# A change to a kernel

A Trainium2 kernel in Tile for eight cores. Each change is traced through the code before it is run; then its result is given, and at the end why.

## The inputs

From the reference program:

~~~python
D_MODEL = 1024
BATCH = 1
SEQ = 1024
DEPTH = 1
DEC_BATCH = 1
DEC_SEQ = 256
PAST_LEN = 128
F32 = jnp.float32
N_MIXERS = 4
EXPAND = 2
E_WIDTH = EXPAND * D_MODEL
NORM_EPS = 1e-6
CHUNK = 64
HG_DK = 128
HG_HEADS = E_WIDTH // HG_DK
HG_DV = E_WIDTH // HG_HEADS
HY_EMB = 33
HY_BANDS = (HY_EMB - 1) // 2
HY_FH = 64
HY_INNER = 2
HY_SHORT = 3
HY_FAST_DECAY = 0.3
HY_SLOW_DECAY = 1.5
HY_TARGET = 1e-2
HY_FILTER_SCALE = 0.05
RT_HEADS = 4
RT_QK = D_MODEL
RT_DK = RT_QK // RT_HEADS
RT_DV = E_WIDTH // RT_HEADS
RT_ROPE_BASE = 10000.0
LRU_CONV = 4
LRU_BLOCKS = 16
LRU_BS = E_WIDTH // LRU_BLOCKS
LRU_C = 8.0
N_HG = len(range(0, DEPTH, N_MIXERS))
N_HY = len(range(1, DEPTH, N_MIXERS))
N_RT = len(range(2, DEPTH, N_MIXERS))
N_LRU = len(range(3, DEPTH, N_MIXERS))
kernel_name = 'hybrid_bidir_interleaved_encoder'
~~~

The reference program's inputs, by name, type and shape, before any split over the cores:

~~~text
x_prompt: bfloat16 [1, 1024, 1024]
x_sample: bfloat16 [1, 256, 1024]
c_prompt: bfloat16 [1, 1024]
c_sample: bfloat16 [1, 1024]
ada_w: bfloat16 [1, 1024, 3072]
ada_b: bfloat16 [1, 3072]
norm_g: bfloat16 [1, 1024]
final_g: bfloat16 [1024]
hg_lb: bfloat16 [2, 2048]
hg_w_in: bfloat16 [1, 1024, 10240]
hg_norm_g: bfloat16 [1, 128]
hg_w_out: bfloat16 [1, 2048, 1024]
hy_w_in: bfloat16 [0, 1024, 8192]
hy_b_in: bfloat16 [0, 8192]
hy_conv_w: bfloat16 [0, 3, 6144]
hy_conv_b: bfloat16 [0, 6144]
hy_f_w1: bfloat16 [0, 33, 64]
hy_f_b1: bfloat16 [0, 64]
hy_f_w2: bfloat16 [0, 2, 64, 64]
hy_f_b2: bfloat16 [0, 2, 64]
hy_f_wout: bfloat16 [0, 64, 4096]
hy_f_freq: bfloat16 [0, 64]
hy_skip: bfloat16 [0, 2048]
hy_w_out: bfloat16 [0, 2048, 1024]
rt_w_in: bfloat16 [0, 1024, 6144]
rt_gn_g: bfloat16 [0, 2048]
rt_w_out: bfloat16 [0, 2048, 1024]
lru_w_in: bfloat16 [0, 1024, 4096]
lru_conv_w: bfloat16 [0, 4, 2048]
lru_conv_b: bfloat16 [0, 2048]
lru_gate_w: bfloat16 [0, 2, 2, 16, 128, 128]
lru_gate_b: bfloat16 [0, 2, 2, 2048]
lru_lambda: bfloat16 [0, 2, 2048]
lru_w_out: bfloat16 [0, 2048, 1024]
~~~

## The kernel

This version passes the check below. Parts that the changes do not touch are left out, as marked.

~~~python
from contextlib import ExitStack
import numpy as np
import ml_dtypes
import concourse.bass as bass
import concourse.tile as tile
from concourse import mybir
from concourse.libnrt import TRN2_NUM_CORES_PER_NODE, ArmIdentity, PhysicalAddress, get_dma_mask_from_physical
from concourse.kernels.custom_comms.mesh import tile_mesh_allgather_device, tile_mesh_alltoall_device
F32 = mybir.dt.float32
BF16 = mybir.dt.bfloat16
U16 = mybir.dt.uint16
ACT = mybir.ActivationFunctionType
ALU = mybir.AluOpType
ALL8 = ("core_a", "core_b", "hbm")
GROUPS = [list(range(8))]
D = 1024
NTOK = 1280
NBLK = 10
NCH = 20
KT = 8
QSCALE = 2.0 ** -6
ONESV = 2.0 ** 12 / 128.0
EPS = 1e-6
TGS = [(0, 256), (256, 256), (512, 512), (1024, 256)]
WGS = [(0, 512, (0, 1)), (512, 512, (2,)), (1024, 256, (3,))]
TG_OF = [0, 0, 1, 1, 2, 2, 2, 2, 3, 3]
SQ_ENG = "avavavavav"
SET_E = "natural_log_exp_and_others"
SET_S = "sigmoid_and_others"
def input_shard_spec():
    return {
        "ada_w": (None, None, ALL8),
        "ada_b": (None, ALL8),
        "hg_lb": (None, ALL8),
    }
def weave(main, side, start=0, every=1):
    side = list(side)
    for i, m in enumerate(main):
        m()
        if i >= start:
            for _ in range(every):
                if side:
                    side.pop(0)()
    for s in side:
        s()
def kernel(tc: tile.TileContext, ins: dict, outs: list) -> None:
# ... lines 47 to 59 left out
    with ExitStack() as es:
        pool = lambda name, bufs, **kw: es.enter_context(tc.tile_pool(name=name, bufs=bufs, **kw))
        cst = pool("cst", 1)
        wk = pool("wk", 2)
        wp = pool("wp", 1)
        psA = pool("psA", 3, space=bass.MemoryType.PSUM)
        psS = pool("psS", 2, space=bass.MemoryType.PSUM)
        psU = pool("psU", 2, space=bass.MemoryType.PSUM)
        psO = pool("psO", 1, space=bass.MemoryType.PSUM)
        es.enter_context(tc.manual_schedule(engines={mybir.EngineType.PE, mybir.EngineType.Activation, mybir.EngineType.DVE}))
        nc.scalar.preload_act_table_set(SET_E)
        sgp = pool("sgp", 1)
        early_es = ExitStack()
        ep = early_es.enter_context(tc.tile_pool(name="early", bufs=1))
        cT = cst.tile([128, 2, 8], BF16, name="cT")
        nc.sync.dma_start(out=cT[:, 0, :], in_=ins["c_prompt"][0, :].rearrange("(p k) -> p k", p=128))
        nc.sync.dma_start(out=cT[:, 1, :], in_=ins["c_sample"][0, :].rearrange("(p k) -> p k", p=128))
        adaw = ep.tile([128, 8, 384], BF16, name="adaw")
        nc.sync.dma_start(out=adaw[:], in_=ins["ada_w"][0].rearrange("(p k) c -> p k c", p=128))
        ident = cst.tile([128, 128], BF16, name="ident")
        nc.sync.dma_start(out=ident[:], in_=ident_d[:, :])
        vecs = cst.tile([128, 128], BF16, name="vecs")
# ... lines 82 to 86 left out
        xt = [ep.tile([128, D], BF16, name=f"x{b}") for b in range(NBLK)]
        wseg = {}
        def load_x(b0, b1):
            for b in range(b0, b1):
                src = xp[0, b * 128:(b + 1) * 128, :] if b < 8 else xs[0, (b - 8) * 128:(b - 7) * 128, :]
                nc.sync.dma_start(out=xt[b][:], in_=src)
        def load_w(sname, seg):
            w = wp.tile([128, 8, 256], BF16, name=f"w_{sname}", tag=f"w_{sname}")
            nc.sync.dma_start(
                out=w[:],
                in_=w_in[0][:, bass.ds(pid * 256 + seg * 2048, 256)].rearrange("(k p) c -> p k c", p=128),
            )
            wseg[sname] = w
# ... lines 100 to 107 left out
        mask = cst.tile([128, 2, 128], U16, name="mask")
        nc.sync.dma_start(out=mask[:], in_=mask_d[:, :, :])
        sel = cst.tile([128, 128], F32, name="sel")
        nc.sync.dma_start(out=sel[:], in_=sel_d[:, :])
        wo_v = w_out[0].rearrange("(r h p) c -> p h r c", h=2, p=128)
        wo0 = cst.tile([128, 8, D], BF16, name="wo0")
        for i in range(2):
            nc.sync.dma_start(out=wo0[:, 4 * i:4 * i + 4, :], in_=wo_v[:, 0, 4 * i:4 * i + 4, :])
        epst = cst.tile([128, 1], F32, name="epst")
        nc.vector.memset(epst[:], EPS)
        ce = cst.tile([128, 16], F32, name="ce")
# ... lines 119 to 121 left out
        cs = cst.tile([128, 2, 8], BF16, name="cs")
        nc.vector.tensor_tensor(cs[:].rearrange("p a b -> p (a b)"), ce[:], cT[:].rearrange("p a b -> p (a b)"), ALU.mult)
        aps = psS.tile([128, 8], F32, name="aps", tag="s")
# ... lines 125 to 128 left out
        vps = psS.tile([128, 128], BF16, name="vps", tag="s")
        nc.tensor.transpose(vps[:], vecs[:], ident[:])
        vv = cst.tile([128, 16], F32, name="vv")
        nc.vector.tensor_copy(vv[:], vps[:, 0:16])
        adam = cst.tile([128, 3, 2], F32, name="adam")
        nc.vector.tensor_tensor(adam[:], aps[:, 0:6].rearrange("p (a b) -> p a b", b=2),
                                vv[:, 8:11].unsqueeze(2).to_broadcast([128, 3, 2]), ALU.add)
        modr = cst.tile([128, 8, 6], F32, name="modr")
        tile_mesh_allgather_device(tc, modr[:], adam[:].rearrange("p a b -> p (a b)"), "R p f -> S p R f", replica_groups=GROUPS)
        mod = modr[:].rearrange("p r (j s) -> p (r j) s", s=2)
        amul = cst.tile([128, 8, 2], F32, name="amul")
        shf = cst.tile([128, 8, 2], F32, name="shf")
        def modulation():
            nc.vector.scalar_tensor_tensor(amul[:], mod[:, 8:16, :], 1.0, vv[:, 0:8].unsqueeze(2).to_broadcast([128, 8, 2]),
                                           ALU.add, ALU.mult)
            nc.vector.tensor_copy(shf[:], mod[:, 0:8, :])
        lbt = cst.tile([128, 4, 2], F32, name="lbt")
        lb = cst.tile([128, 2], F32, name="lb")
        oml = cst.tile([128, 2], F32, name="oml")
        noml = cst.tile([128, 2], F32, name="noml")
        ngs = cst.tile([128, 1], F32, name="ngs")
        mx, e0, e1, sm = (lbt[:, i, :] for i in range(4))
        def lower_bound_exp():
            l0, l1 = vv[:, 11:13], vv[:, 13:15]
            nc.vector.tensor_tensor(mx, l0, l1, ALU.max)
            nc.vector.tensor_tensor(e0, l0, mx, ALU.subtract)
            nc.vector.tensor_tensor(e1, l1, mx, ALU.subtract)
            nc.scalar.activation(lbt[:, 1:3, :], lbt[:, 1:3, :], ACT.Exp)
        def lower_bound():
            nc.vector.tensor_tensor(sm, e0, e1, ALU.add)
            nc.vector.reciprocal(sm, sm)
            nc.vector.tensor_tensor(lb[:], e0, sm, ALU.mult)
            nc.vector.tensor_tensor(oml[:], e1, sm, ALU.mult)
            nc.vector.tensor_scalar(noml[:], oml[:], -1.0, None, ALU.mult)
            nc.vector.tensor_scalar(ngs[:], vv[:, 15:16], 1.0 / QSCALE, None, ALU.mult)
        ps_rot = [(psA, "a"), (psS, "s"), (psU, "u"), (psO, "o")]
        rot = [0, 0, 0, 1, 1, 2, 2, 3]
        hT = [cst.tile([128, 8, n], BF16, name=f"hT{gi}") for gi, (t0, n) in enumerate(TGS)]
        dgs = {}
        ss = cst.tile([128, NBLK], F32, name="ss")
        def square(b):
            junk = ep.tile([128, D], BF16, name="junk", tag="junk", bufs=3)
            if SQ_ENG[b] == "a":
                nc.scalar.activation(junk[:], xt[b][:], ACT.Square, accum_out=ss[:, b:b + 1])
            else:
                eng = nc.vector if SQ_ENG[b] == "v" else nc.gpsimd
                eng.scalar_tensor_tensor(junk[:], xt[b][:], 1.0, xt[b][:], ALU.mult, ALU.mult, accum_out=ss[:, b:b + 1])
        mhalf = cst.tile([128, 8], F32, name="mhalf")
        nc.gpsimd.memset(mhalf[:], -0.5)
        def rstd(b0, b1, on_pool=False):
            r = ss[:, b0:b1]
            if on_pool:
                nc.gpsimd.tensor_scalar(r, r, 1.0 / D, EPS, ALU.mult, ALU.add)
                nc.gpsimd.tensor_tensor(r, r, mhalf[:, 0:b1 - b0], ALU.pow)
            else:
                nc.scalar.activation(r, r, ACT.Ln, scale=1.0 / D, bias=epst[:])
                nc.scalar.activation(r, r, ACT.Exp, scale=-0.5)
            for b in range(b0, b1):
                dg = ep.tile([128, 128], BF16, name="dg", tag="dg", bufs=10)
                nc.vector.tensor_scalar(dg[:], ident[:], ss[:, b:b + 1], None, ALU.mult)
                dgs[b] = dg
        xcnt = [0]
        def xT_group(gi, k, wide):
            t0, n = TGS[gi]
            nb = n // 128
            sq = 0 if gi < 3 else 1
            if wide:
                pp, tg = ps_rot[rot[xcnt[0] % 8]]
            else:
                pp, tg = ps_rot[(1, 1, 2, 2, 3)[xcnt[0] % 5]]
            ps = pp.tile([128, 512], F32, name="xps", tag=tg)
            xcnt[0] += 1
            for j in range(nb):
                nc.tensor.matmul(ps[:, 128 * j:128 * j + 128], lhsT=xt[t0 // 128 + j][:, 128 * k:128 * k + 128],
                                 rhs=dgs[t0 // 128 + j][:], start=True, stop=True)
            if k % 2 == 0:
                nc.scalar.activation(hT[gi][:, k, :], ps[:, 0:n], ACT.Identity, scale=amul[:, k, sq:sq + 1], bias=shf[:, k, sq:sq + 1])
            else:
                nc.vector.tensor_scalar(hT[gi][:, k, :], ps[:, 0:n], amul[:, k, sq:sq + 1], shf[:, k, sq:sq + 1], ALU.mult, ALU.add)
# ... lines 208 to 218 left out
        ones = cst.tile([128, 128], BF16, name="ones")
        nc.gpsimd.memset(ones[:], ONESV)
        rmask = cst.tile([128, 640], BF16, name="rmask")
        nc.gpsimd.memset(rmask[:], 1.0)
        nc.gpsimd.memset(rmask[:].rearrange("p (c j) -> p c j", j=32)[:, :, 0:1], 0.0)
        sgs = {(h, d): sgp.tile([128, NTOK], F32, name=f"sg{h}{d}", tag=f"sg{h}{d}") for h in range(2) for d in range(2)}
        def proj_mm(w, c0, gi):
            n = TGS[gi][1]
            ps = psA.tile([128, 512], F32, name="ps", tag="a")
            for k in range(8):
                nc.tensor.matmul(ps[:, 0:n], lhsT=w[:, k, c0:c0 + 128], rhs=hT[gi][:, k, :], start=(k == 0), stop=(k == 7))
            return ps[:, 0:n]
        def p_f(h, d, gi):
            t0, n = TGS[gi]
            ps = proj_mm(wseg["ff" if d == 0 else "fb"], 128 * h, gi)
            nc.scalar.activation(sgs[h, d][:, t0:t0 + n], ps, ACT.Sigmoid)
        def proj_wide(w, c0, wi):
            ps = psA.tile([128, 512], F32, name="ps", tag="a")
            for gi in WGS[wi][2]:
                o0, n = TGS[gi][0] - WGS[wi][0], TGS[gi][1]
                for k in range(8):
                    nc.tensor.matmul(ps[:, o0:o0 + n], lhsT=w[:, k, c0:c0 + 128], rhs=hT[gi][:, k, :], start=(k == 0), stop=(k == 7))
            return ps[:, 0:WGS[wi][1]]
        qs = {}
        def p_q(h, wi):
            t0, n, _ = WGS[wi]
            if h not in qs:
                qs[h] = sgp.tile([128, NTOK], BF16, name="qs", tag="qs")
            ps = proj_wide(wseg["q"], 128 * h, wi)
            sg = wk.tile([128, 512], F32, name="sgt", tag="sgt")
            nc.scalar.activation(sg[:, 0:n], ps, ACT.Sigmoid)
            nc.vector.scalar_tensor_tensor(qs[h][:, t0:t0 + n], ps, QSCALE, sg[:, 0:n], ALU.mult, ALU.mult)
        zr = {}
        def p_z(h, wi):
            t0, n, _ = WGS[wi]
            if h not in zr:
                zr[h] = sgp.tile([128, NTOK], F32, name=f"zr{h}", tag=f"sg0{h}")
            ps = proj_wide(wseg["z"], 128 * h, wi)
            nc.scalar.activation(zr[h][:, t0:t0 + n], ps, ACT.Copy)
        kks = {}
        def mk_kk(h, d):
            kk = sgp.tile([128, NTOK], BF16, name=f"kk{d}", tag=f"kk{d}")
            nc.scalar.activation(kk[:], sgs[h, d][:], ACT.Identity, scale=noml[:, h:h + 1], bias=oml[:, h:h + 1])
            kks[h, d] = kk
        gb = cst.tile([128, D], BF16, name="gb")
        gbs = cst.tile([128, 256], BF16, name="gbs")
        gate16 = cst.tile([128, 2, 8], BF16, name="gate16")
        gT = cst.tile([16, 128], BF16, name="gT")
        gdram = nc.dram_tensor("gate_rows", [2, 8, 128], BF16, kind="Internal")
        def gate_rows():
            nc.vector.tensor_copy(gate16[:], mod[:, 16:24, :].rearrange("p k s -> p s k"))
            gps = psS.tile([16, 128], BF16, name="gps", tag="s")
            nc.tensor.transpose(gps[:], gate16[:].rearrange("p s k -> p (s k)"), ident[:])
            nc.vector.tensor_copy(gT[:], gps[:])
            nc.sync.dma_start(out=gdram[:, :, :].rearrange("s k p -> (s k) p"), in_=gT[:])
            nc.sync.dma_start(out=gb[:], in_=gdram[0, :, :].rearrange("k p -> (k p)").partition_broadcast(128))
            for j in range(4):
                nc.sync.dma_start(out=gbs[32 * j:32 * j + 32, :],
                                  in_=gdram[1, 2 * j:2 * j + 2, :].rearrange("k p -> (k p)").partition_broadcast(32))
        nc.scalar.preload_act_table_set(SET_S)
        P = lambda fn, *a: (lambda: fn(*a))
        p_f(0, 0, 0)
        p_f(1, 0, 0)
        for k in range(8):
            xT_group(1, k, False)
        p_f(0, 1, 0)
        p_f(1, 1, 0)
        for b in range(4, 10):
            square(b)
        rstd(4, 8, True)
        rstd(8, 10, True)
        weave([P(p_f, 0, 0, 1), P(p_f, 1, 0, 1), P(p_f, 0, 1, 1), P(p_f, 1, 1, 1)],
              [P(xT_group, 2, k, False) for k in range(8)], 0, 2)
        weave([P(p_f, 0, 0, 2), P(p_f, 0, 1, 2), P(p_q, 0, 0)],
              [P(xT_group, 3, k, False) for k in range(8)], 0, 3)
        for d in range(2):
            p_f(0, d, 3)
            mk_kk(0, d)
        p_q(0, 1)
        p_q(0, 2)
        gate_rows()
        early_es.close()
        main_es = ExitStack()
        hd = main_es.enter_context(tc.tile_pool(name="hd", bufs=1, reuse_waits="tile"))
        vfull = hd.tile([128, NBLK, 256], BF16, name="vfull")
        Pb, kx, gX = [[], []], [], []
        for d in range(2):
            for h in range(2):
                p = hd.tile([128, NBLK, 128], BF16, name=f"P{h}{d}")
                nc.gpsimd.memset(p[:], 0.0)
                Pb[h].append(p)
            p = hd.tile([128, NTOK], BF16, name=f"kx{d}")
            nc.gpsimd.memset(p[:], 0.0)
            kx.append(p)
            p = hd.tile([128, NCH, 32], F32, name=f"gX{d}")
            nc.gpsimd.memset(p[:, :, 31:32] if d == 0 else p[:, :, 0:1], 0.0)
            gX.append(p)
        def p_v(b2):
            ps = psA.tile([128, 512], F32, name="ps", tag="a")
            for bb in range(2):
                b = 2 * b2 + bb
                gi = TG_OF[b]
                tl = b * 128 - TGS[gi][0]
                for k in range(8):
                    nc.tensor.matmul(ps[:, 256 * bb:256 * bb + 256], lhsT=hT[gi][:, k, tl:tl + 128], rhs=wseg["v"][:, k, :],
                                     start=(k == 0), stop=(k == 7))
            nc.scalar.activation(vfull[:, 2 * b2:2 * b2 + 2, :].rearrange("p b c -> p (b c)"), ps[:], ACT.Copy)
        fl = lambda ap: ap.rearrange("p c j -> p (c j)")
        nat = lambda t: t[:].rearrange("p (c h j) -> p h c j", h=2, j=32)
        c64 = lambda t: t[:].rearrange("p (c j) -> p c j", j=64)
        b2c = lambda t: t[:].rearrange("p (b c j) -> p b c j", c=2, j=64)
        bc64 = lambda ap: ap.unsqueeze(2).to_broadcast([128, NBLK, 64])
        def gating(h, d, res):
            sg3 = c64(sgs[h, d])
            sc, bi = oml[:, h:h + 1], lb[:, h:h + 1]
            gI = hd.tile([128, NCH, 32], F32, name="gI", tag="gI", bufs=2)
            gE = hd.tile([128, NCH], F32, name="gE", tag="gE", bufs=2)
            dd = hd.tile([128, 2, NCH, 32], F32, name="dd", tag="dd", bufs=2)
            f, l = d, 1 - d
            lr = hd.tile([128, 2, NCH], F32, name="lr", tag="lr", bufs=2)
            lq = hd.tile([128, 3, NBLK], F32, name="lq", tag="lq", bufs=2)
            x1 = hd.tile([128, NBLK, 2], BF16, name="x1", tag="x1", bufs=2)
            x2 = hd.tile([128, NBLK, 2], BF16, name="x2", tag="x2", bufs=2)
            x3 = hd.tile([128, 2, NBLK], BF16, name="x3", tag="x3", bufs=2)
            ww = hd.tile([128, NBLK], F32, name="ww", tag=f"ww{d}", bufs=2)
            two = lambda ap: ap.rearrange("p (b c) -> p b c", c=2)
            ctx = {}
            def s1():
                if d == 0:
                    nc.scalar.activation(gI[:], sg3[:, :, 32:64], ACT.Ln, scale=sc, bias=bi)
                    nc.vector.tensor_tensor_scan(fl(dd[:, 1]), rmask[:], fl(gI[:]), 0.0, ALU.mult, ALU.add)
                else:
                    nc.scalar.activation(gI[:], sg3[:, :, 0:32], ACT.Ln, scale=sc, bias=bi)
                    nc.vector.tensor_tensor_scan(fl(dd[:, 0])[:, ::-1], rmask[:], fl(gI[:])[:, ::-1], 0.0, ALU.mult, ALU.add)
            def s2():
                if d == 0:
                    nc.scalar.activation(gX[0][:, :, 0:31], sg3[:, :, 1:32], ACT.Ln, scale=sc, bias=bi)
                    nc.scalar.activation(gE[:], sg3[:, :, 0], ACT.Ln, scale=sc, bias=bi)
                    nc.vector.tensor_tensor_scan(fl(dd[:, 0])[:, ::-1], rmask[:], fl(gX[0][:])[:, ::-1], 0.0, ALU.mult, ALU.subtract)
# ... lines 358 to 366 left out
                nc.vector.tensor_tensor(lq[:, 0, :], e1b[:, :, f], wb[:, :, l], ALU.add)
                nc.vector.tensor_tensor(lq[:, 1, :], r2b[:, :, l], wb[:, :, f], ALU.add)
                nc.vector.tensor_tensor(lq[:, 2, :], wb[:, :, f], wb[:, :, l], ALU.add)
                ctx["e1"] = e1b
                ddf = dd[:].rearrange("p h c j -> p (h c j)")
                nc.vector.tensor_scalar(ddf, ddf, -86.0, 86.0, ALU.max, ALU.min)
            def s3():
                ei = hd.tile([128, NTOK], BF16, name="ei", tag="ei")
                nc.scalar.activation(nat(ei), dd[:], ACT.Exp, scale=-1.0)
                nc.scalar.activation(x1[:], ctx["e1"], ACT.Exp)
                nc.scalar.activation(x3[:], lq[:, 0:2, :], ACT.Exp)
                nc.scalar.activation(ww[:], lq[:, 2, :], ACT.Exp)
                nc.scalar.activation(x2[:], two(lr[:, 0, :]), ACT.Exp)
                kt = hd.tile([128, NTOK], BF16, name=f"kt{d}", tag=f"kt{d}")
                kb = hd.tile([128, NTOK], BF16, name=f"kb{d}", tag=f"kb{d}")
                khx = hd.tile([128, NBLK, 64], BF16, name=f"khx{d}", tag=f"khx{d}")
                nc.vector.tensor_tensor(kt[:], kks[h, d][:], ei[:], ALU.mult)
                nc.vector.tensor_tensor(b2c(kb)[:, :, f], b2c(kt)[:, :, f], bc64(x3[:, 0, :]), ALU.mult)
                nc.vector.tensor_tensor(b2c(kb)[:, :, l], b2c(kt)[:, :, l], bc64(x1[:, :, l]), ALU.mult)
                nc.gpsimd.tensor_copy(nat(kx[d])[:, d], nat(kt)[:, d])
                nc.vector.tensor_tensor(khx[:], b2c(kt)[:, :, f], bc64(x1[:, :, f]), ALU.mult)
                res.update(kt=kt, kb=kb, khx=khx, ww=ww)
            def s4():
                ee = hd.tile([128, NTOK], BF16, name="ee", tag="ee")
                nc.scalar.activation(nat(ee), dd[:], ACT.Exp)
                qt = hd.tile([128, NTOK], BF16, name=f"qt{d}", tag=f"qt{d}")
                qb = hd.tile([128, NTOK], BF16, name=f"qb{d}", tag=f"qb{d}", bufs=2)
                qhx = hd.tile([128, NBLK, 64], BF16, name=f"qhx{d}", tag=f"qhx{d}")
                nc.vector.tensor_tensor(qt[:], qs[h][:], ee[:], ALU.mult)
                nc.gpsimd.tensor_tensor(qhx[:], b2c(qt)[:, :, l], bc64(x2[:, :, l]), ALU.mult)
                nc.gpsimd.tensor_tensor(b2c(qb)[:, :, f], b2c(qt)[:, :, f], bc64(x2[:, :, f]), ALU.mult)
                nc.gpsimd.tensor_tensor(b2c(qb)[:, :, l], b2c(qt)[:, :, l], bc64(x3[:, 1, :]), ALU.mult)
                res.update(qt=qt, qb=qb, qhx=qhx)
            return [s1, s2, s3, s4]
        BG = ((0, 4), (4, 4), (8, 2))
        def att_kT(h, g):
            steps = []
            for d in range(2):
                kT = hd.tile([128, NBLK, 128], BF16, name=f"kT{d}", tag=f"kT{d}", bufs=2 - d)
                g[d]["kT"] = kT
                for b0, nb in ((8, 2), (0, 4), (4, 4)) if d == 0 else ((8, 2), (4, 4), (0, 4)):
                    def f(d=d, b0=b0, nb=nb, kT=kT):
                        tp = psS.tile([128, 512], BF16, name="tp", tag="s")
                        for j in range(nb):
                            nc.tensor.transpose(tp[:, 128 * j:128 * j + 128], g[d]["kb"][:, 128 * (b0 + j):128 * (b0 + j) + 128], ident[:])
                        nc.scalar.activation(kT[:, b0:b0 + nb, :].rearrange("p b c -> p (b c)"), tp[:, 0:128 * nb], ACT.Copy)
                    steps.append(f)
            return steps
        def att_state(h, g):
            Sp = [hd.tile([128, NBLK, 128], BF16, name=f"Sp{d}", tag=f"Sp{d}") for d in range(2)]
            for d in range(2):
                g[d]["Sp"] = Sp[d]
            steps = []
            for bls in (((8, 0, 1, 2), (9, 7, 6, 5)), ((3, 4, 5, 6), (4, 3, 2, 1))):
                def fn(bls=bls):
                    us = []
                    for d in range(2):
                        ups = psU.tile([128, 4, 128], F32, name="ups", tag="u")
                        for jj, b in enumerate(bls[d]):
                            nc.tensor.matmul(ups[:, jj], lhsT=g[d]["kT"][:, b, :], rhs=vfull[:, b, 128 * h:128 * h + 128], start=True, stop=True)
                        us.append(ups)
                    for i in range(4):
                        for d in range(2):
                            b = bls[d][i]
                            U = us[d][:, i, :]
                            if b in ((0, 8) if d == 0 else (7, 9)):
                                nc.vector.tensor_copy(Sp[d][:, b, :], U)
                            else:
                                prv = b - 1 if d == 0 else b + 1
                                nc.vector.scalar_tensor_tensor(Sp[d][:, b, :], Sp[d][:, prv, :], g[d]["ww"][:, b:b + 1], U, ALU.mult, ALU.add)
                steps.append(fn)
            return steps
        half = lambda ap, hf: ap.rearrange("p (c h j) -> p h c j", h=2, j=32)[:, hf]
        def att_scores(h, g):
            steps = []
            for d in range(2):
                for b0, nb in ((8, 2), (0, 4), (4, 4)):
                    def f(b0=b0, nb=nb, d=d):
                        f, l = d, 1 - d
                        sp = psS.tile([128, 512], F32, name="sps", tag="s")
                        for j in range(nb):
                            b = b0 + j
                            spb = sp[:, 128 * j:128 * j + 128]
                            for keys, hf in ((g[d]["kt"], 1 - d), (kx[d], d)):
                                for c in range(2):
                                    cs_ = slice(128 * b + 64 * c, 128 * b + 64 * c + 64)
                                    hs = slice(128 * b + 64 * c + 32 * hf, 128 * b + 64 * c + 32 * hf + 32)
                                    nc.tensor.matmul(spb[64 * c:64 * c + 64, 64 * c + 32 * hf:64 * c + 32 * hf + 32],
                                                     lhsT=keys[:, cs_], rhs=g[d]["qt"][:, hs], start=True, stop=True, skip_group_check=True)
                            sl_ = slice(128 * b + 64 * l, 128 * b + 64 * l + 64)
                            sf_ = slice(128 * b + 64 * f, 128 * b + 64 * f + 64)
                            cr = [(f, l, g[d]["khx"][:, b, :], g[d]["qhx"][:, b, :]),
                                  (l, f, g[d]["kb"][:, sl_], g[d]["qb"][:, sf_])]
                            for (rc_, cc_, lh, rh) in (cr if f == 0 else cr[::-1]):
                                nc.tensor.matmul(spb[64 * rc_:64 * rc_ + 64, 64 * cc_:64 * cc_ + 64], lhsT=lh, rhs=rh,
                                                 start=True, stop=True, skip_group_check=True)
                        nc.vector.copy_predicated(Pb[h][d][:, b0:b0 + nb, :], mask[:, d, :].unsqueeze(1).to_broadcast([128, nb, 128]), sp[:, 0:128 * nb].rearrange("p (b c) -> p b c", c=128))
                    steps.append(f)
            return steps
        og = [cst.tile([128, 8, 160], BF16, name=f"og{h}") for h in range(2)]
        def og_view(h, b0, nb):
            return og[h][:, b0:b0 + nb, 0:128] if b0 < 8 else og[h][:, :, 128:160]
        def att_out(h, g, zg, banks):
            steps = []
            for i, (b0, nb) in enumerate(((8, 2), (0, 4), (4, 4))):
                n = 128 * nb
                pp, tg = banks[i]
                st = {}
                def fo_(b0=b0, nb=nb, n=n, pp=pp, tg=tg, st=st):
                    ops = pp.tile([128, 512], F32, name="ops", tag=tg)
                    for j in range(nb):
                        b = b0 + j
                        mms = []
                        for d in range(2):
                            mms.append((128 * j, 128, vfull[:, b, 128 * h:128 * h + 128], Pb[h][d][:, b, :]))
                        for d in range(2):
                            if b not in ((0, 8) if d == 0 else (7, 9)):
                                prv = b - 1 if d == 0 else b + 1
                                mms.append((128 * j, 128, g[d]["Sp"][:, prv, :], g[d]["qb"][:, 128 * b:128 * b + 128]))
                        for i, (o0, w, l, r) in enumerate(mms):
                            nc.tensor.matmul(ops[:, o0:o0 + w], lhsT=l, rhs=r, start=(i == 0), stop=(i == len(mms) - 1), skip_group_check=True)
                    o2 = wk.tile([128, 512], BF16, name="o2", tag="o2")
                    nc.scalar.activation(o2[:, 0:n], ops[:, 0:n], ACT.Square)
                    st.update(ops=ops, o2=o2)
                def fn_(b0=b0, nb=nb, n=n, st=st):
                    ms = psS.tile([128, 512], F32, name="ms", tag="s")
                    nc.tensor.matmul(ms[:, 0:n], lhsT=ones[:], rhs=st["o2"][:, 0:n], start=True, stop=True)
                    lnm = wk.tile([128, 512], F32, name="lnm", tag="sgt")
                    nc.scalar.activation(lnm[:, 0:n], ms[:, 0:n], ACT.Ln, bias=epst[:])
                    rs = wk.tile([128, 512], BF16, name="rs", tag="rs")
                    nc.scalar.activation(rs[:, 0:n], lnm[:, 0:n], ACT.Exp, scale=-0.5)
                    t = 128 if b0 < 8 else 32
                    v3 = lambda ap: ap.rearrange("p (s t) -> p s t", t=t)
                    if zg is None:
                        nc.vector.tensor_tensor(og_view(h, b0, nb), v3(st["ops"][:, 0:n]), v3(rs[:, 0:n]), ALU.mult)
                    else:
                        nc.vector.tensor_tensor(og_view(h, b0, nb), v3(st["oz"][:, 0:n]), v3(rs[:, 0:n]), ALU.mult)
                def fz_(b0=b0, n=n, st=st):
                    oz = wk.tile([128, 512], BF16, name="oz", tag="oz")
                    nc.vector.tensor_tensor(oz[:, 0:n], st["ops"][:, 0:n], zg()[:, 128 * b0:128 * b0 + n], ALU.mult)
                    st.update(oz=oz)
                steps.append((fo_, fn_, fz_ if zg is not None else (lambda: None)))
            return steps
        nc.scalar.preload_act_table_set(SET_E)
        gA, gB = [{}, {}], [{}, {}]
        g0, g1 = gating(0, 0, gA[0]), gating(0, 1, gA[1])
        g0[0]()
        g0[1]()
        p_z(0, 0)
        g1[0]()
        g1[1]()
        p_z(0, 1)
        p_z(0, 2)
        g0[2]()
        p_z(1, 0)
        g0[3]()
        p_z(1, 1)
        g1[2]()
        p_z(1, 2)
        g1[3]()
        nc.scalar.preload_act_table_set(SET_S)
        zgs = {}
        def z_gate(h):
            zs = hd.tile([128, NTOK], BF16, name="zs", tag="zs")
            nc.scalar.activation(zs[:], zr[h][:], ACT.Sigmoid)
            zg = hd.tile([128, NTOK], BF16, name=f"zg{h}")
            nc.vector.scalar_tensor_tensor(zg[:], zr[h][:], ngs[:], zs[:], ALU.mult, ALU.mult)
            zgs[h] = zg
        kTA, scA = att_kT(0, gA), att_scores(0, gA)
        p_f(1, 0, 2)
        kTA[0]()
        kTA[1]()
        kTA[2]()
        p_f(1, 0, 3)
        mk_kk(1, 0)
        p_f(1, 1, 2)
        scA[0]()
        scA[1]()
        scA[2]()
        p_f(1, 1, 3)
        mk_kk(1, 1)
        kTA[3]()
        kTA[4]()
        kTA[5]()
        p_q(1, 0)
        scA[3]()
        scA[4]()
        scA[5]()
        z_gate(0)
        p_q(1, 1)
        p_q(1, 2)
        z_gate(1)
        nc.scalar.preload_act_table_set(SET_E)
        stA = att_state(0, gA)
        outA = att_out(0, gA, lambda: zgs[0], ((psO, "o"), (psA, "a"), (psA, "a")))
        g0, g1 = gating(1, 0, gB[0]), gating(1, 1, gB[1])
        kTB, scB = att_kT(1, gB), att_scores(1, gB)
        g0[0]()
        g0[1]()
        p_v(0)
        g1[0]()
        g1[1]()
        p_v(1)
        p_v(2)
        g0[2]()
        p_v(3)
        g0[3]()
        p_v(4)
        stA[0]()
        kTB[0]()
        kTB[1]()
        kTB[2]()
        stA[1]()
        g1[2]()
        for f_ in scB[0:3]:
            f_()
        outA[0][0]()
        outA[0][2]()
        outA[1][0]()
        outA[1][2]()
        g1[3]()
        outA[0][1]()
        outA[2][0]()
        outA[2][2]()
        outA[1][1]()
        kTB[3]()
        kTB[4]()
        kTB[5]()
        outA[2][1]()
        rc = [cst.tile([128, 8, 160], BF16, name=f"rc{h}") for h in range(2)]
        tile_mesh_alltoall_device(tc, rc[0][:], og[0][:], replica_groups=GROUPS)
        wo1 = []
        for i, tg in enumerate(("ff", "fb", "q", "v")):
            w = wp.tile([128, 2, D], BF16, name=f"wo1_{i}", tag=f"w_{tg}")
            nc.sync.dma_start(out=w[:], in_=wo_v[:, 1, 2 * i:2 * i + 2, :])
            wo1.append(w)
        wsel = lambda h, R: wo0[:, R, :] if h == 0 else wo1[R // 2][:, R % 2, :]
        yp = {}
        def op_prompt(h, R):
            if not yp:
                for hf in range(2):
                    yp[hf] = psA.tile([128, 512], F32, name="ps", tag="a")
            for hf in range(2):
                nc.tensor.matmul(yp[hf][:], lhsT=rc[h][:, R, 0:128], rhs=wsel(h, R)[:, 512 * hf:512 * hf + 512],
                                 start=(h == 0 and R == 0), stop=(h == 1 and R == 7))
        def op_sample(h):
            if "s" not in yp:
                yp["s"] = psA.tile([128, 512], F32, name="ps", tag="a")
            for R in range(8):
                for j in range(4):
                    nc.tensor.matmul(yp["s"][32 * j:32 * j + 32, 0:256], lhsT=rc[h][:, R, 128:160], rhs=wsel(h, R)[:, 256 * j:256 * j + 256],
                                     start=(h == 0 and R == 0), stop=(h == 1 and R == 7), skip_group_check=True)
        stB = att_state(1, gB)
        outB = att_out(1, gB, lambda: zgs[1], ((psO, "o"), (psU, "u"), (psU, "u")))
        fill = [P(op_prompt, 0, R) for R in range(8)] + [P(op_sample, 0)]
        def fpop(n):
            for _ in range(n):
                if fill:
                    fill.pop(0)()
        stB[0]()
        for f_ in scB[3:6]:
            f_()
        stB[1]()
        o0, o1, o2_ = outB
        o0[0](); o0[2](); o1[0](); o1[2](); o0[1](); o2_[0](); o2_[2](); fpop(2); o1[1](); fpop(2); o2_[1]()
        fpop(9)
        tile_mesh_alltoall_device(tc, rc[1][:], og[1][:], replica_groups=GROUPS)
        main_es.close()
        lt = es.enter_context(tc.tile_pool(name="late", bufs=1, reuse_waits="tile"))
        xown = lt.tile([128, D], BF16, name="xown")
        nc.sync.dma_start(out=xown[:], in_=xp[0][bass.ds(pid * 128, 128), :])
        xsown = lt.tile([128, 256], BF16, name="xsown")
        fing = lt.tile([128, D], BF16, name="fing")
        nc.sync.dma_start(out=fing[:], in_=ins["final_g"][:].partition_broadcast(128))
        fings = lt.tile([128, 256], BF16, name="fings")
# ... lines 642 to 645 left out
        yr = lt.tile([128, 1280], F32, name="yr")
        fo = lt.tile([128, 1280], BF16, name="fo")
        fss = lt.tile([128, 4], F32, name="fss")
        every = lt.tile([128, 7, 1280], BF16, name="every")
        nc.gpsimd.memset(every[:], 0.0)
        junk = lt.tile([128, D], BF16, name="junk")
        yf = lt.tile([128, 1280], F32, name="yf")
# ... lines 653 to 660 left out
        sps = psS.tile([128, 512], F32, name="sps", tag="s")
# ... lines 662 to 701 left out
~~~

## The check

Each version is built for the chip and then run in the instruction-level simulator with its race detector on. The run must end, and the outputs must be finite and agree with the reference within bounds. A version can fail by a data race, a semaphore race, a deadlock, NaN or inf, wrong values, a read of memory that it has not written, or a refusal by the build. The simulator fills memory that was never written with NaN and refuses most reads of bytes that still belong to an earlier tile. Tile gives a tile its slot at its first write; tiles of one tag take their slots in the order in which the code first writes them, while other ready work may be reordered; a deadlock over slots is found when the kernel is built. The race detector takes semaphore waits and drains, with what follows from them, as order. Queue order serves between TensorE's matmuls and transposes, except in the row-tile case below; on another engine it does not order a compute instruction's write after an earlier compute instruction's read, whatever the distance. It also counts as data races, when nothing orders them, two engines on one PSUM bank and 32-partition quadrant, reads included; two matmuls from different row tiles of one tiling mode into one bank and quadrant; and two Pool instructions in which different Q7 cores both read or both write the same 16 partitions, the cores being counted from each operand's start partition. A wait on an engine's compute instruction covers its earlier compute instructions. Most reads of SBUF or PSUM bytes last written under another tensor's name are refused, padding included.

## Change 1, to the kernel above

~~~diff
--- before.py
+++ after.py
@@ -163,7 +163,7 @@
             nc.vector.tensor_scalar(ngs[:], vv[:, 15:16], 1.0 / QSCALE, None, ALU.mult)
         ps_rot = [(psA, "a"), (psS, "s"), (psU, "u"), (psO, "o")]
         rot = [0, 0, 0, 1, 1, 2, 2, 3]
-        hT = [cst.tile([128, 8, n], BF16, name=f"hT{gi}") for gi, (t0, n) in enumerate(TGS)]
+        hT = [cst.tile([128, 8, n], BF16, name=f"hT{gi}", tag=f"hT{gi}") for gi, (t0, n) in enumerate(TGS)]
         dgs = {}
         ss = cst.tile([128, NBLK], F32, name="ss")
         def square(b):
@@ -243,22 +243,31 @@
         def p_q(h, wi):
             t0, n, _ = WGS[wi]
             if h not in qs:
-                qs[h] = sgp.tile([128, NTOK], BF16, name="qs", tag="qs")
+                qs[h] = hd.tile([128, NTOK], BF16, name=f"qs{h}")
             ps = proj_wide(wseg["q"], 128 * h, wi)
-            sg = wk.tile([128, 512], F32, name="sgt", tag="sgt")
-            nc.scalar.activation(sg[:, 0:n], ps, ACT.Sigmoid)
-            nc.vector.scalar_tensor_tensor(qs[h][:, t0:t0 + n], ps, QSCALE, sg[:, 0:n], ALU.mult, ALU.mult)
+            nc.scalar.activation(qs[h][:, t0:t0 + n], ps, ACT.Copy, scale=QSCALE)
+        def q_gate(h):
+            sm_ = hd.tile([128, NTOK], BF16, name="sgm", tag="sgm", bufs=2)
+            nc.scalar.activation(sm_[:], qs[h][:], ACT.Sigmoid, scale=1.0 / QSCALE)
+            nc.gpsimd.tensor_tensor(qs[h][:], qs[h][:], sm_[:], ALU.mult)
         zr = {}
         def p_z(h, wi):
             t0, n, _ = WGS[wi]
             if h not in zr:
-                zr[h] = sgp.tile([128, NTOK], F32, name=f"zr{h}", tag=f"sg0{h}")
+                zr[h] = sgp.tile([128, NTOK], BF16, name=f"zr{h}", tag=f"sg0{h}")
             ps = proj_wide(wseg["z"], 128 * h, wi)
             nc.scalar.activation(zr[h][:, t0:t0 + n], ps, ACT.Copy)
+        def z_gate(h):
+            sm_ = hd.tile([128, NTOK], BF16, name="sgm", tag="sgm", bufs=2)
+            nc.scalar.activation(sm_[:], zr[h][:], ACT.Sigmoid)
+            nc.gpsimd.tensor_tensor(zr[h][:], zr[h][:], sm_[:], ALU.mult)
         kks = {}
-        def mk_kk(h, d):
-            kk = sgp.tile([128, NTOK], BF16, name=f"kk{d}", tag=f"kk{d}")
-            nc.scalar.activation(kk[:], sgs[h, d][:], ACT.Identity, scale=noml[:, h:h + 1], bias=oml[:, h:h + 1])
+        def mk_kk(h, d, eng):
+            kk = sgp.tile([128, NTOK], BF16, name=f"kk{h}{d}")
+            if eng == "a":
+                nc.scalar.activation(kk[:], sgs[h, d][:], ACT.Identity, scale=noml[:, h:h + 1], bias=oml[:, h:h + 1])
+            else:
+                nc.vector.tensor_scalar(kk[:], sgs[h, d][:], noml[:, h:h + 1], oml[:, h:h + 1], ALU.mult, ALU.add)
             kks[h, d] = kk
         gb = cst.tile([128, D], BF16, name="gb")
         gbs = cst.tile([128, 256], BF16, name="gbs")
@@ -281,22 +290,30 @@
         p_f(1, 0, 0)
         for k in range(8):
             xT_group(1, k, False)
+        square(4)
+        square(5)
         p_f(0, 1, 0)
+        square(6)
+        square(7)
         p_f(1, 1, 0)
-        for b in range(4, 10):
-            square(b)
         rstd(4, 8, True)
+        square(8)
+        square(9)
         rstd(8, 10, True)
         weave([P(p_f, 0, 0, 1), P(p_f, 1, 0, 1), P(p_f, 0, 1, 1), P(p_f, 1, 1, 1)],
-              [P(xT_group, 2, k, False) for k in range(8)], 0, 2)
-        weave([P(p_f, 0, 0, 2), P(p_f, 0, 1, 2), P(p_q, 0, 0)],
-              [P(xT_group, 3, k, False) for k in range(8)], 0, 3)
-        for d in range(2):
-            p_f(0, d, 3)
-            mk_kk(0, d)
-        p_q(0, 1)
-        p_q(0, 2)
-        gate_rows()
+              [P(xT_group, 2, k, False) for k in range(8)], 0, 3)
+        weave([P(p_f, 0, 0, 2), P(p_f, 0, 1, 2)],
+              [P(xT_group, 3, k, False) for k in range(8)], 0, 4)
+        p_f(0, 0, 3)
+        mk_kk(0, 0, "v")
+        p_f(0, 1, 3)
+        mk_kk(0, 1, "v")
+        p_f(1, 0, 2)
+        p_f(1, 0, 3)
+        mk_kk(1, 0, "v")
+        p_f(1, 1, 2)
+        p_f(1, 1, 3)
+        mk_kk(1, 1, "v")
         early_es.close()
         main_es = ExitStack()
         hd = main_es.enter_context(tc.tile_pool(name="hd", bufs=1, reuse_waits="tile"))
@@ -332,7 +349,7 @@
             sg3 = c64(sgs[h, d])
             sc, bi = oml[:, h:h + 1], lb[:, h:h + 1]
             gI = hd.tile([128, NCH, 32], F32, name="gI", tag="gI", bufs=2)
-            gE = hd.tile([128, NCH], F32, name="gE", tag="gE", bufs=2)
+            gE = hd.tile([128, NCH], F32, name="gE", tag="gE", bufs=3)
             dd = hd.tile([128, 2, NCH, 32], F32, name="dd", tag="dd", bufs=2)
             f, l = d, 1 - d
             lr = hd.tile([128, 2, NCH], F32, name="lr", tag="lr", bufs=2)
@@ -384,25 +401,27 @@
                 nc.vector.tensor_tensor(b2c(kb)[:, :, f], b2c(kt)[:, :, f], bc64(x3[:, 0, :]), ALU.mult)
                 nc.vector.tensor_tensor(b2c(kb)[:, :, l], b2c(kt)[:, :, l], bc64(x1[:, :, l]), ALU.mult)
                 nc.gpsimd.tensor_copy(nat(kx[d])[:, d], nat(kt)[:, d])
-                nc.vector.tensor_tensor(khx[:], b2c(kt)[:, :, f], bc64(x1[:, :, f]), ALU.mult)
+                nc.gpsimd.tensor_tensor(khx[:], b2c(kt)[:, :, f], bc64(x1[:, :, f]), ALU.mult)
                 res.update(kt=kt, kb=kb, khx=khx, ww=ww)
             def s4():
-                ee = hd.tile([128, NTOK], BF16, name="ee", tag="ee")
+                ee = hd.tile([128, NTOK], BF16, name="ee", tag="ee", bufs=2)
                 nc.scalar.activation(nat(ee), dd[:], ACT.Exp)
+                ctx["ee"] = ee
+            def s5():
                 qt = hd.tile([128, NTOK], BF16, name=f"qt{d}", tag=f"qt{d}")
                 qb = hd.tile([128, NTOK], BF16, name=f"qb{d}", tag=f"qb{d}", bufs=2)
                 qhx = hd.tile([128, NBLK, 64], BF16, name=f"qhx{d}", tag=f"qhx{d}")
-                nc.vector.tensor_tensor(qt[:], qs[h][:], ee[:], ALU.mult)
+                nc.vector.tensor_tensor(qt[:], qs[h][:], ctx["ee"][:], ALU.mult)
                 nc.gpsimd.tensor_tensor(qhx[:], b2c(qt)[:, :, l], bc64(x2[:, :, l]), ALU.mult)
                 nc.gpsimd.tensor_tensor(b2c(qb)[:, :, f], b2c(qt)[:, :, f], bc64(x2[:, :, f]), ALU.mult)
                 nc.gpsimd.tensor_tensor(b2c(qb)[:, :, l], b2c(qt)[:, :, l], bc64(x3[:, 1, :]), ALU.mult)
                 res.update(qt=qt, qb=qb, qhx=qhx)
-            return [s1, s2, s3, s4]
+            return [s1, s2, s3, s4, s5]
         BG = ((0, 4), (4, 4), (8, 2))
         def att_kT(h, g):
             steps = []
             for d in range(2):
-                kT = hd.tile([128, NBLK, 128], BF16, name=f"kT{d}", tag=f"kT{d}", bufs=2 - d)
+                kT = hd.tile([128, NBLK, 128], BF16, name=f"kT{d}", tag=f"kT{d}", bufs=1)
                 g[d]["kT"] = kT
                 for b0, nb in ((8, 2), (0, 4), (4, 4)) if d == 0 else ((8, 2), (4, 4), (0, 4)):
                     def f(d=d, b0=b0, nb=nb, kT=kT):
@@ -418,23 +437,19 @@
                 g[d]["Sp"] = Sp[d]
             steps = []
             for bls in (((8, 0, 1, 2), (9, 7, 6, 5)), ((3, 4, 5, 6), (4, 3, 2, 1))):
-                def fn(bls=bls):
-                    us = []
-                    for d in range(2):
+                for d in range(2):
+                    def fn(bl=bls[d], d=d):
                         ups = psU.tile([128, 4, 128], F32, name="ups", tag="u")
-                        for jj, b in enumerate(bls[d]):
+                        for jj, b in enumerate(bl):
                             nc.tensor.matmul(ups[:, jj], lhsT=g[d]["kT"][:, b, :], rhs=vfull[:, b, 128 * h:128 * h + 128], start=True, stop=True)
-                        us.append(ups)
-                    for i in range(4):
-                        for d in range(2):
-                            b = bls[d][i]
-                            U = us[d][:, i, :]
+                        for i, b in enumerate(bl):
+                            U = ups[:, i, :]
                             if b in ((0, 8) if d == 0 else (7, 9)):
                                 nc.vector.tensor_copy(Sp[d][:, b, :], U)
                             else:
                                 prv = b - 1 if d == 0 else b + 1
                                 nc.vector.scalar_tensor_tensor(Sp[d][:, b, :], Sp[d][:, prv, :], g[d]["ww"][:, b:b + 1], U, ALU.mult, ALU.add)
-                steps.append(fn)
+                    steps.append(fn)
             return steps
         half = lambda ap, hf: ap.rearrange("p (c h j) -> p h c j", h=2, j=32)[:, hf]
         def att_scores(h, g):
@@ -463,7 +478,7 @@
                         nc.vector.copy_predicated(Pb[h][d][:, b0:b0 + nb, :], mask[:, d, :].unsqueeze(1).to_broadcast([128, nb, 128]), sp[:, 0:128 * nb].rearrange("p (b c) -> p b c", c=128))
                     steps.append(f)
             return steps
-        og = [cst.tile([128, 8, 160], BF16, name=f"og{h}") for h in range(2)]
+        og = [cst.tile([128, 8, 160], BF16, name="og0"), None]
         def og_view(h, b0, nb):
             return og[h][:, b0:b0 + nb, 0:128] if b0 < 8 else og[h][:, :, 128:160]
         def att_out(h, g, zg, banks):
@@ -497,95 +512,90 @@
                     nc.scalar.activation(rs[:, 0:n], lnm[:, 0:n], ACT.Exp, scale=-0.5)
                     t = 128 if b0 < 8 else 32
                     v3 = lambda ap: ap.rearrange("p (s t) -> p s t", t=t)
-                    if zg is None:
-                        nc.vector.tensor_tensor(og_view(h, b0, nb), v3(st["ops"][:, 0:n]), v3(rs[:, 0:n]), ALU.mult)
-                    else:
-                        nc.vector.tensor_tensor(og_view(h, b0, nb), v3(st["oz"][:, 0:n]), v3(rs[:, 0:n]), ALU.mult)
+                    nc.vector.scalar_tensor_tensor(og_view(h, b0, nb), v3(st["oz"][:, 0:n]), ngs[:], v3(rs[:, 0:n]), ALU.mult, ALU.mult)
                 def fz_(b0=b0, n=n, st=st):
                     oz = wk.tile([128, 512], BF16, name="oz", tag="oz")
-                    nc.vector.tensor_tensor(oz[:, 0:n], st["ops"][:, 0:n], zg()[:, 128 * b0:128 * b0 + n], ALU.mult)
+                    nc.vector.tensor_tensor(oz[:, 0:n], st["ops"][:, 0:n], zg[:, 128 * b0:128 * b0 + n], ALU.mult)
                     st.update(oz=oz)
-                steps.append((fo_, fn_, fz_ if zg is not None else (lambda: None)))
+                steps.append((fo_, fn_, fz_))
             return steps
         nc.scalar.preload_act_table_set(SET_E)
         gA, gB = [{}, {}], [{}, {}]
-        g0, g1 = gating(0, 0, gA[0]), gating(0, 1, gA[1])
-        g0[0]()
-        g0[1]()
+        a0, a1 = gating(0, 0, gA[0]), gating(0, 1, gA[1])
+        b0_, b1_ = gating(1, 0, gB[0]), gating(1, 1, gB[1])
+        kTA, kTB = att_kT(0, gA), att_kT(1, gB)
+        a0[0]()
+        a0[1]()
+        p_q(0, 0)
+        a1[0]()
+        a1[1]()
+        p_q(0, 1)
+        p_q(0, 2)
+        gate_rows()
+        a0[2]()
+        p_q(1, 0)
+        a0[3]()
+        p_q(1, 1)
+        p_q(1, 2)
+        a1[2]()
         p_z(0, 0)
-        g1[0]()
-        g1[1]()
+        a1[3]()
         p_z(0, 1)
-        p_z(0, 2)
-        g0[2]()
-        p_z(1, 0)
-        g0[3]()
-        p_z(1, 1)
-        g1[2]()
-        p_z(1, 2)
-        g1[3]()
-        nc.scalar.preload_act_table_set(SET_S)
-        zgs = {}
-        def z_gate(h):
-            zs = hd.tile([128, NTOK], BF16, name="zs", tag="zs")
-            nc.scalar.activation(zs[:], zr[h][:], ACT.Sigmoid)
-            zg = hd.tile([128, NTOK], BF16, name=f"zg{h}")
-            nc.vector.scalar_tensor_tensor(zg[:], zr[h][:], ngs[:], zs[:], ALU.mult, ALU.mult)
-            zgs[h] = zg
-        kTA, scA = att_kT(0, gA), att_scores(0, gA)
-        p_f(1, 0, 2)
         kTA[0]()
         kTA[1]()
         kTA[2]()
-        p_f(1, 0, 3)
-        mk_kk(1, 0)
-        p_f(1, 1, 2)
+        p_z(0, 2)
+        b0_[0]()
+        p_z(1, 0)
+        b0_[1]()
+        kTA[3]()
+        p_z(1, 1)
+        kTA[4]()
+        kTA[5]()
+        p_z(1, 2)
+        nc.scalar.preload_act_table_set(SET_S)
+        q_gate(0)
+        p_v(0)
+        q_gate(1)
+        p_v(1)
+        a0[4]()
+        a1[4]()
+        z_gate(0)
+        p_v(2)
+        z_gate(1)
+        p_v(3)
+        nc.scalar.preload_act_table_set(SET_E)
+        stA, scA = att_state(0, gA), att_scores(0, gA)
+        outA = att_out(0, gA, zr[0], ((psO, "o"), (psA, "a"), (psA, "a")))
+        b1_[0]()
+        b1_[1]()
+        p_v(4)
+        stA[0]()
         scA[0]()
         scA[1]()
         scA[2]()
-        p_f(1, 1, 3)
-        mk_kk(1, 1)
-        kTA[3]()
-        kTA[4]()
-        kTA[5]()
-        p_q(1, 0)
+        b0_[2]()
+        b0_[3]()
+        stA[1]()
         scA[3]()
         scA[4]()
         scA[5]()
-        z_gate(0)
-        p_q(1, 1)
-        p_q(1, 2)
-        z_gate(1)
-        nc.scalar.preload_act_table_set(SET_E)
-        stA = att_state(0, gA)
-        outA = att_out(0, gA, lambda: zgs[0], ((psO, "o"), (psA, "a"), (psA, "a")))
-        g0, g1 = gating(1, 0, gB[0]), gating(1, 1, gB[1])
-        kTB, scB = att_kT(1, gB), att_scores(1, gB)
-        g0[0]()
-        g0[1]()
-        p_v(0)
-        g1[0]()
-        g1[1]()
-        p_v(1)
-        p_v(2)
-        g0[2]()
-        p_v(3)
-        g0[3]()
-        p_v(4)
-        stA[0]()
+        b0_[4]()
+        stA[2]()
+        b1_[2]()
+        stA[3]()
+        b1_[3]()
         kTB[0]()
         kTB[1]()
         kTB[2]()
-        stA[1]()
-        g1[2]()
-        for f_ in scB[0:3]:
-            f_()
+        b1_[4]()
         outA[0][0]()
         outA[0][2]()
+        stB, scB = att_state(1, gB), att_scores(1, gB)
         outA[1][0]()
         outA[1][2]()
-        g1[3]()
         outA[0][1]()
+        stB[0]()
         outA[2][0]()
         outA[2][2]()
         outA[1][1]()
@@ -593,7 +603,9 @@
         kTB[4]()
         kTB[5]()
         outA[2][1]()
-        rc = [cst.tile([128, 8, 160], BF16, name=f"rc{h}") for h in range(2)]
+        stB[1]()
+        rc = [cst.tile([128, 8, 160], BF16, name=f"rc{h}", tag=f"hT{h}") for h in range(2)]
+        og[1] = cst.tile([128, 8, 160], BF16, name="og1", tag="hT3")
         tile_mesh_alltoall_device(tc, rc[0][:], og[0][:], replica_groups=GROUPS)
         wo1 = []
         for i, tg in enumerate(("ff", "fb", "q", "v")):
@@ -616,17 +628,18 @@
                 for j in range(4):
                     nc.tensor.matmul(yp["s"][32 * j:32 * j + 32, 0:256], lhsT=rc[h][:, R, 128:160], rhs=wsel(h, R)[:, 256 * j:256 * j + 256],
                                      start=(h == 0 and R == 0), stop=(h == 1 and R == 7), skip_group_check=True)
-        stB = att_state(1, gB)
-        outB = att_out(1, gB, lambda: zgs[1], ((psO, "o"), (psU, "u"), (psU, "u")))
+        outB = att_out(1, gB, zr[1], ((psO, "o"), (psU, "u"), (psU, "u")))
         fill = [P(op_prompt, 0, R) for R in range(8)] + [P(op_sample, 0)]
         def fpop(n):
             for _ in range(n):
                 if fill:
                     fill.pop(0)()
-        stB[0]()
+        stB[2]()
+        for f_ in scB[0:3]:
+            f_()
+        stB[3]()
         for f_ in scB[3:6]:
             f_()
-        stB[1]()
         o0, o1, o2_ = outB
         o0[0](); o0[2](); o1[0](); o1[2](); o0[1](); o2_[0](); o2_[2](); fpop(2); o1[1](); fpop(2); o2_[1]()
         fpop(9)
~~~

### Trace

**Step 1. The hunks in order.**
- `hT` gets explicit tags `hT0`..`hT3` in `cst`.
- `p_q` puts `qs0`/`qs1` in `hd` and stores q·QSCALE by ACT Copy. `q_gate` adds Sigmoid and an in-place Pool multiply, with tag `sgm`, 2 slots.
- `zr` becomes BF16 on tags `sg00`/`sg01`. `z_gate` works in place.
- `mk_kk` uses one tile per (h, d), on ACT or DVE.
- Front end: squares are interleaved, weave rates change, all `p_f` and `mk_kk` come before `early_es.close()`.
- `gating`: `gE` 3 slots, `khx` on Pool, `ee` 2 slots, s4 split into s4 and s5.
- `kT0` drops to one slot; `att_state` gives four per-direction steps.
- `og[1]`, `rc[0]`, `rc[1]` take tags `hT3`, `hT0`, `hT1`.
- `att_out` applies `ngs` at the end and takes a tile for `zg`.
- The main order is rewritten.

**Step 2. Names and space.** `p_q` uses `hd`, bound later in `kernel`, but its first call, `p_q(0, 0)`, follows `hd = main_es.enter_context(...)`. `kk{h}{d}` has a name and no tag; `name=f"P{h}{d}"` on the one variable `p` with bufs=1 already keeps four live tiles, so names separate tags. Bytes per partition: `cst` loses three 2560-byte tiles, -7680. `sgp` loses `qs` and gains two `kk`, +2560. `hd` gains `qs0`, `qs1`, two `sgm`, one `ee` (12800) and 96 for `gE`, and loses a `kT0`, `zs`, two `zg` (10240), giving +2656. The sum is -2464, and beside `early` the footprint falls too. Space closes.

**Step 3. Front end.** `weave` with every=3: after `p_f(0,0,1)` come `xT_group(2,0..2)`, after `p_f(1,0,1)` k=3..5, after the third k=6,7. `dgs[4..7]` exist from `rstd(4, 8, True)`. The second weave places k=0..3 then 4..7 of group 3, so `p_f(0, 0, 3)` finds `hT[3]` complete. `p_f(1,0,2)` reads `hT[2]`, finished in the first weave. `sgs[1,d]` is written over 0..255, 256..511, 512..1023, 1024..1279 before `mk_kk(1, d, "v")` reads all 1280. Two `[P,1]` fp32 pointer scalars on DVE share a dtype, which the Trainium skill's page on DVE scalar operands requires.

**Step 4. Does `zr` land on live `sg`?** Tag `sg00` is read by `mk_kk(0,0)` and by `a0[0]`, `a0[1]`; `p_z(0, 0)` comes after those. `sg01` is read by `a1[0]`, `a1[1]`, and `p_z(1, 0)` comes later still. `b0_` and `b1_` read `sgs[1,*]`, tags `sg10`/`sg11`, untouched. The three windows 0..511, 512..1023, 1024..1279 write all 1280 columns before `z_gate`. Closed by the order of the printed calls.

**Step 5. Gating values.** Was: q·QSCALE·sigmoid(q). Now `qs` holds q/64 and Sigmoid has `scale=1.0 / QSCALE`, which is sigmoid(q). The Pool product is in place, element on element, BF16 in SBUF. For z, `oz` = ops·z·sigmoid(z), then `scalar_tensor_tensor(..., ngs[:], rs, mult, mult)` yields the same product. Only BF16 rounding is added. Tables: Sigmoid falls between `SET_S` and `SET_E`; the Copies are filler functions, present in every set by the Trainium skill's page on activation LUTs.

**Step 6. Two-slot tags of `gating`.** Lines of `s2` are left out, partly hiding `e1b`, `wb` and `r2b`; the printed reads in `s3` are used.
- `dd`: slot of a0 is last read in `a0[3]`; `b0_[0]` writes later. a1's by `a1[3]`; `b1_[0]` later.
- `lr`, `lq`: a0's last printed reads are in `a0[2]`, before `b0_[1]`; a1's in `a1[2]`, before `b1_[1]`.
- `x2`, `x3`: now read in s5. `b0_[2]` writes the third tile; `a0[4]` stands before it. `b1_[2]` follows `a1[4]`.
- `ee`: a0 and a1 fill both slots; `b0_[3]` follows `a0[4]`, `b1_[3]` follows `a1[4]`.

No first write waits on a later reader here.

**Step 7. One-slot tags `kt`, `kb`, `khx`, `qt`, `qhx`, and `kx`.** `b0_[2]` refills `kt0`, `kb0`, `khx0`, `kx[0]`; readers are `kTA[0..2]` and `scA[0..2]`, all placed before it. `b0_[4]` refills `qt0`, `qhx0`, after the same scores. `b1_[2]` and `b1_[4]` follow `scA[3..5]` and `kTA[3..5]`. `qb` has two slots, so A's lives until `outA`. `khx` on Pool reads `kt` from DVE and `x1` from ACT, tracked dependencies, all starting at partition 0, so each Q7 core keeps its own partitions.

**Step 8. `kT0` with one slot.** `stA[0]`,`[2]` read `kT0`, `stA[1]`,`[3]` read `kT1`. `kTB[0]` comes after `stA[3]`, so both are released in time. State chain d=0: blocks 8 (copy), 0 (copy), 1, 2 in step 0, then 3 using `Sp[2]`, 4, 5, 6. d=1: 9 and 7 copies, 6, 5, then 4 using 5. Values are unchanged.

**Step 9. `Sp0`: does `stB[0]` overwrite what `outA[2][0]` needs?** `Sp0` has one slot. The code order is `outA[0][1]`, `stB[0]`, `outA[2][0]`, and `outA[2][0]` reads A's `Sp[0][3..6]`. B's `Sp0` first write must therefore wait for A's release, which includes a reader later in the text. Is that a cycle? DVE stalls at B's copy of block 8. PE goes through the matmuls of `stB[0]`, into a psU slot whose earlier tile `stA[2]` DVE has already drained, reading `kT0` already copied by ACT. PE then does `outA[2][0]`: inputs `Pb[0]`, `vfull`, A's `Sp` and `qb` are complete. Its psA slot: the sequence is `p_v(2)`, `p_v(3)`, `p_v(4)`, outA[1], outA[2], so outA[2] takes `p_v(3)`'s, evacuated by ACT. None of this needs DVE past `stB[0]`. PE finishes, A's `Sp0` is released, DVE resumes. It is a stall, not a ring. `stB[1]` for `Sp1` stands after `outA[2][1]`.

**Step 10. Same question for the other slots around that stall.** The `ms` of `outA[0][1]` takes a psS slot last used by `tp`, drained by ACT. `outA[0][0]` uses psO. `outA[1][1]` needs o2 from ACT only. No PE instruction up to `outA[2][0]` waits on DVE behind the stall, so the finding of Step 9 stands.

**Step 11. `rc` and `og1` on `hT` slots.** `hT[0]`'s last reader is `p_v(0)`, `hT[1]`'s `p_v(1)`, `hT[3]`'s `p_v(4)`, all far before. Each 2560-byte tile fits 8·256·2 = 4096. `og[1]` is set before `outB` runs, and its views cover columns 0..127 of all eight and 128..159, so no stale bytes are sent. Could a faster peer write `rc[0]` while this core reads `hT[0]`? The collective takes `rc[0][:]` as its output, so this core's part depends on the slot, and its peers wait for the ready signals; its body is not printed.

**Step 12. Tail.** `stB[2]`, scB[0:3], `stB[3]`, scB[3:6] precede `outB`. psU then turns over after DVE has read the two `ups`. The psA trio `yp` is as before.

**Step 13. Weighing.** No certain fault was found. The riskiest new access is B's `Sp0` write ahead of `outA[2][0]`; PE's in-order independence from DVE there closes it. Second is `rc` on a recycled slot under remote writes. The forecast is a pass.

Verdict before the run: it passes the check (chance of passing: 80 in 100).

### Result

The version passed the check.

## Why change 1 passed

A near version deadlocked:

~~~text
concourse.bass_interp.DeadlockException: Deadlock detected!
Tile kt0_1086 (needed by I-1089, InstTensorTensor from kernel.py::400) is waiting for a slot of tag 'kt0' (without tag= or offset=, a tile's tag is its name) of pool 'hd' (bufs=1); all of that tag's slots are held by kt0_763.
Tile ei_1262 (needed by I-1263, InstActivation from kernel.py::392) is waiting for a slot of tag 'ei' (without tag= or offset=, a tile's tag is its name) of pool 'hd' (bufs=1); all of that tag's slots are held by ei_1080.
If the tiles on a line above must be live at the same time, raise bufs= for their tag or give some of them another tag.
[cut]
~~~

From that version to this one:

~~~diff
--- before.py
+++ after.py
@@ -571,9 +571,9 @@
         b1_[1]()
         p_v(4)
-        b0_[2]()
         stA[0]()
         scA[0]()
         scA[1]()
         scA[2]()
+        b0_[2]()
         b0_[3]()
         stA[1]()
~~~

The place that could most easily have broken is `b0_[2]()`. Its `s3` first writes head 1's `kt0`, whose tag has one slot in `hd`. Head 0's `kt0` in that slot is still read by the matmuls of `scA[0]`, `scA[1]` and `scA[2]`. Here those three stand before `b0_[2]()`, so nothing that frees the slot queues behind its write.

The near version put `b0_[2]()` ahead of `stA[0]()` and the three scores. Its message has kt0_1086, needed by the InstTensorTensor I-1089, waiting on kt0_763. By the hunk that begins at line 401, line 400 is the `kt` multiply of `s3`, and only `a0[2]()` and then `b0_[2]()` write a `kt0`, so this is head 1's multiply against head 0's tile. The rest of the ring is read from the code, since the message is cut and does not print it. DVE is manually ordered, so each score's `copy_predicated` waits behind that multiply. `psS` has two slots, so `scA[2]` needs one that `scA[0]`'s `copy_predicated` frees, while `kt0` is freed only after `scA[2]` reads it. The second line (ei_1262 behind ei_1080) is the `ei` Exp of `b1_[2]` on ACT, since line 392 is that activation in `s3` and `b1_[2]()` is the next call after `b0_[2]()` that writes `ei`; it is held by the same stuck multiply, which reads `ei`.

The deciding rule, from the check's text and the code: a tile takes its slot at its first write, and a manually ordered engine cannot pass that write. In the kernel before the change, head 0's scores also preceded head 1's `g0[2]()`.

The trace in hindsight. The forecast was right. Step 7 decided it: it lists `scA[0..2]` among the readers of the tiles that `b0_[2]` refills, `kt0` included, "all placed before it", which is exactly the order the near version broke. Step 13 instead ranked `Sp0` as the riskiest access; that ring was rightly refuted in Step 9, and the pass agrees. Recounted: 12800 + 96 - 10240 = 2656, and -7680 + 2560 + 2656 = -2464. Step 6 rested partly on the left-out lines of `s2`, and Step 11 on an unprinted collective body. The result settles both for the simulator, as it does the slot turnover of Steps 8 to 10. Chip behaviour is not run.

To carry over. When a call that refills a one-slot tag is moved within manually ordered queues, check that every reader of the old tile comes earlier in the text, and if one does not, whether that reader needs the engine stalled at the refill to go past it, for instance to free a PSUM slot.
